# A change to a kernel

A Trainium2 kernel in raw Bass. Each change is traced through the code before it is run; then its result is given, and at the end why.

## The inputs

From the reference program:

~~~python
D_MODEL = 1024
BATCH = 1
SEQ = 1024
DEPTH = 1
DEC_BATCH = 1
DEC_SEQ = 64
PAST_LEN = 2048
CHUNK = 64
SB_HEADS = 16
SB_HEAD_DIM = 64
SB_WIDTH = SB_HEADS * SB_HEAD_DIM
SB_BLOCK = 128
GM_GROUPS = 8
GM_GROUP_DIM = 128
GM_WIDTH = GM_GROUPS * GM_GROUP_DIM
GM_CHUNK = 128
D_FF = 2816
CONV_WIDTH = 3
EPS = 1e-6
IN_WIDTH = 2 * GM_WIDTH + 3 * SB_WIDTH
kernel_name = "hybrid_stream_gmlp_stickbreak_convffn"
_drawn_inputs = setup_inputs
def setup_inputs(seed: int = 0) -> dict:
    key = jax.random.key(seed)
    ks = jax.random.split(key, 32)
    f32 = jnp.float32
    def nrm(k, shape, scale):
        return jax.random.normal(k, shape, f32) * scale
    def gain(k, shape):
        return 1.0 + 0.02 * jax.random.normal(k, shape, f32)
    L = DEPTH
    return {
        "x_prompt": nrm(ks[0], (BATCH, SEQ, D_MODEL), 1.0),
        "x_sample": nrm(ks[1], (DEC_BATCH, DEC_SEQ, D_MODEL), 1.0),
        "cache_sb_k": nrm(ks[2], (L, DEC_BATCH, PAST_LEN, SB_HEADS, SB_HEAD_DIM), 1.0),
        "cache_sb_v": nrm(ks[3], (L, DEC_BATCH, PAST_LEN, SB_HEADS, SB_HEAD_DIM), 1.0),
        "state_ffn_conv": nrm(ks[4], (L, DEC_BATCH, CONV_WIDTH - 1, 2 * D_FF), 1.0),
        "g_pre_mix": gain(ks[5], (L, D_MODEL)),
        "w_in": nrm(ks[6], (L, D_MODEL, IN_WIDTH), D_MODEL ** -0.5),
        "ln_v_g": gain(ks[7], (L, GM_WIDTH)),
        "ln_v_b": nrm(ks[8], (L, GM_WIDTH), 0.02),
        "w_s": nrm(ks[9], (L, GM_GROUPS, GM_CHUNK, GM_CHUNK), 0.5 * GM_CHUNK ** -0.5),
        "b_s": gain(ks[10], (L, GM_GROUPS, GM_CHUNK)),
        "w_gate": nrm(ks[11], (L, D_MODEL, 2 * D_MODEL), D_MODEL ** -0.5),
        "b_gate": nrm(ks[12], (L, 2 * D_MODEL), 0.01),
        "w_branch_a": nrm(ks[13], (L, GM_WIDTH, D_MODEL), GM_WIDTH ** -0.5),
        "w_branch_b": nrm(ks[14], (L, SB_WIDTH, D_MODEL), SB_WIDTH ** -0.5),
        "w_o": nrm(ks[15], (L, D_MODEL, D_MODEL), D_MODEL ** -0.5),
        "g_post_mix": gain(ks[16], (L, D_MODEL)),
        "g_pre_ffn": gain(ks[17], (L, D_MODEL)),
        "w_up": nrm(ks[18], (L, D_MODEL, 2 * D_FF), D_MODEL ** -0.5),
        "w_conv": nrm(ks[19], (L, CONV_WIDTH, 2 * D_FF), CONV_WIDTH ** -0.5),
        "b_conv": nrm(ks[20], (L, 2 * D_FF), 0.02),
        "w_down": nrm(ks[21], (L, D_FF, D_MODEL), D_FF ** -0.5),
        "g_post_ffn": gain(ks[22], (L, D_MODEL)),
    }
def setup_inputs(seed=0):
    import zlib
    import numpy as np
    out = dict(_drawn_inputs(seed))
    spreads = {}
    factors = {'ln_v_g': 22.955,
     'ln_v_b': 24.162,
     'b_s': 5.163,
     'b_gate': 8.0,
     'g_post_mix': 3.481,
     'g_pre_ffn': 2.776,
     'b_conv': 3.462,
     'g_post_ffn': 49.63,
     'cache_sb_k': 3.872}
    for name, (base, spread) in spreads.items():
        noise = np.random.default_rng([zlib.crc32(name.encode()), seed]).standard_normal(out[name].shape)
        drawn = base * np.exp(spread * noise) if base else spread * noise
        out[name] = __import__('jax').numpy.asarray(drawn.astype(out[name].dtype))
    for name, factor in factors.items():
        out[name] = (out[name] * factor).astype(out[name].dtype)
    return out
~~~

## The kernel

This version passes the check below. Parts that the changes do not touch are left out, as marked.

~~~python
from contextlib import ExitStack
import concourse.bass as bass
from concourse import mybir
from concourse.alu_op_type import AluOpType as ALU
ACT = mybir.ActivationFunctionType
F32 = mybir.dt.float32
F32R = mybir.dt.float32r
I32 = mybir.dt.int32
P = 128
D = 1024
KT = D // P
SEQ, DEC, PAST = 1024, 64, 2048
# ... lines 13 to 15 left out
FF = 2816
FT = FF // P
GAP = 2
COLS = GAP + SEQ + GAP + DEC
NCH = 3
CH = COLS // NCH
# ... lines 22 to 27 stand in the diff
def rows(m):
    return P if m < TILES - 1 else DEC
def col(m):
    return GAP + m * P if m < TILES - 1 else SCOL
class Place:
    def __init__(self, nc, start, size):
        self.nc, self.at, self.end = nc, start, start + size
    def __call__(self, name, shape, dtype=F32):
        size = 4
        for n in shape[1:]:
            size *= n
        t = self.nc.alloc_sbuf_tensor_at(name, shape, dtype, offset=self.at)
        self.at += (size + 31) // 32 * 32
        assert self.at <= self.end, (name, self.at - self.end)
        return t
class Sems:
    def __init__(self, nc, stack, phase):
        self.nc, self.phase, self.known = nc, phase, {}
        stack.callback(self.give_back)
# ... lines 47 to 49 left out
    def __call__(self, name):
        if name not in self.known:
            self.known[name] = self.nc.alloc_semaphore(f"{self.phase}_{name}")
        return self.known[name]
class Chain:
    def __init__(self, eng, sem, start=0):
        self.eng, self.sem, self.n = eng, sem, start
    def step(self, ins):
        self.n += 1
        ins.then_inc(self.sem, 1)
# ... lines 60 to 65 stand in the diff
        self.hi = place(f"{phase}_w_hi", [P, slots, SLOT], F32R)
# ... lines 67 to 74 stand in the diff
    def split_one(self, pool, n, uses, slot, parity):
        pool.wait_ge(self.raw_ready[parity], (uses + 1) * 16)
        hold(pool, self.passed)
        self.nc.gpsimd.tensor_scalar(self.hi[:, slot, :], self.raw[:, parity, :], 1.0, 0.0,
                                     ALU.mult, ALU.add).then_inc(self.split, 1)
        pool.wait_ge(self.split, n * 2 + (self.CREDIT + 1))
        self.nc.gpsimd.tensor_tensor(self.lo[:, slot, :], self.raw[:, parity, :],
                                     self.hi[:, slot, :].bitcast(F32), ALU.subtract).then_inc(self.split, 1)
    def ready(self, pe, n):
        pe.wait_ge(self.split, n * 2 + (self.CREDIT + 2))
def hold(eng, passed):
    eng.sem_inc(passed)
def three_passes(nc, out, stat_hi, stat_lo, mov_hi, mov_lo, first, last):
    nc.tensor.matmul(out, stat_hi, mov_lo, start=first, stop=False)
# ... lines 89 to 106 left out
def build_layer(nc, a, o):
    base = (nc.sbuf_base + 63) // 64 * 64
    small = Place(nc, base, 3072)
    region = COLS * KT * 4 * 2
    r0 = base + 3072
    r1 = r0 + region
    rf = r1 + region
    f_size = nc.sbuf_usable_end - rf
    ident = small("ident", [P, P])
    par = small("par", [P, 512])
    def dram(name, shape):
        return nc.dram_tensor(name, shape, F32, kind="Internal").ap()
    u_dram = dram("u_scratch", (SEQ + DEC, D))
    q_dram = dram("q_scratch", (SEQ + DEC, D))
    ta_dram = dram("ta_scratch", (KT, P, COLS))
    gb_dram = dram("gb_scratch", (KT, P, COLS))
    x2_dram = dram("x2_scratch", (SEQ + DEC, D))
    def pair_of(name, start):
        pl = Place(nc, start, region)
        return pl(name + "_hi", [P, KT, COLS], F32R), pl(name + "_lo", [P, KT, COLS], F32R)
    hT = pair_of("hT", r0)
    yaT = pair_of("yaT", r1)
    ybT = pair_of("ybT", r0)
    mgT = pair_of("mergedT", r1)
    v_tok = nc.alloc_sbuf_tensor_at("v_tok", [P, TILES, D], F32, offset=rf)
    v_bytes = TILES * D * 4
    phase_project(nc, a, o, ident, par, hT, v_tok, u_dram, q_dram, r1, region, rf + v_bytes, f_size - v_bytes)
    phase_gating(nc, a, o, ident, par, v_tok, yaT, u_dram, rf + v_bytes, f_size - v_bytes)
    phase_gates(nc, a, par, hT, yaT, ta_dram, gb_dram, rf, f_size)
    phase_prompt_attention(nc, o, ident, ybT, q_dram, r1, region + f_size)
    phase_sample_attention(nc, a, o, ident, ybT, q_dram, r1, region + f_size)
    phase_merge(nc, a, ybT, mgT, ta_dram, gb_dram, rf, f_size)
    phase_output(nc, a, ident, mgT, x2_dram, r0, region, rf, f_size)
    phase_ffn(nc, a, o, ident, par, mgT, x2_dram, r0, region, rf, f_size)
def phase_project(nc, a, o, ident, par, hT, v_tok, u_dram, q_dram, r1, r1_size, rf, rf_size):
    w_in = a["w_in"][0].rearrange("(k p) c -> p k c", p=P)
    with ExitStack() as ctx:
        s = Sems(nc, ctx, "p1")
        f = Place(nc, rf, rf_size)
        ring_place = Place(nc, r1, r1_size)
        ring = Weights(nc, s, "p1", 8, f, ring_place)
        par_rows = ring_place("par_rows", [P, 4, P])
        g_row = f("g_pre_row", [P, D])
        lng = f("ln_g_row", [P, D])
        lnb = f("ln_b_row", [P, D])
        stage = f("stage", [P, 3, 512])
        ss = f("ss", [P, TILES])
        rstd = f("rstd", [P, TILES])
        tmp = f("rs_tmp", [P, TILES])
        stats = f("stats", [P, 2, 6])
        mv = f("mean_var", [P, TILES, 2])
        psA = ctx.enter_context(nc.psum_tensor("p1_psA", [P, 2, KT, P], F32))
        psB = ctx.enter_context(nc.psum_tensor("p1_psB", [P, 3, 512], F32))
        psP = ctx.enter_context(nc.psum_tensor("p1_psP", [P, 512], F32))
        x_tok = nc.alloc_sbuf_tensor_at("x_tok", [P, TILES, D], F32, offset=rf - TILES * D * 4)
        NM = 5
        NORM = 3
        with nc.Block() as block:
            @block.sync
            def _(sp):
                for m in range(TILES):
                    if m == NORM:
                        sp.dma_start(g_row[:, :], a["g_pre_mix"].to_broadcast([P, D])).then_inc(s("g_ready"), 16)
# ... lines 170 to 176 left out
            def _(pool):
                ring.start_pool(pool)
                nc.gpsimd.memset(ident[:], 0.0).then_inc(s("ident"), 1)
                pool.wait_ge(s("ident"), 1)
                nc.gpsimd.affine_select(out=ident[:], in_=ident[:], compare_op=ALU.not_equal, fill=1.0, base=0,
                                        pattern=[[-1, P]], channel_multiplier=1).then_inc(s("ident"), 1)
# ... lines 183 to 188 left out
            def _(pe):
                pe.sem_inc(s("proj_ready"), 2 * TILES)
                pe.wait_ge(s("ident"), 2)
# ... lines 192 to 206 left out
                with pe.Fori(0, NM) as i:
                    for c in range(2):
                        ring.ready(pe, i * 8 + 4 * c + 3)
                        for m in range(TILES):
                            n = c * TILES + m
                            pe.wait_ge(s("proj_free"), i * 2 * TILES + n + 1)
                            for k in range(KT):
                                slot, at = 4 * c + k // 2, (k % 2) * 512
# ... lines 215 to 220 left out
            def _(act):
                act.sem_inc(s("proj_free"), 3)
                for b in range(3):
                    act.sem_inc(s(f"stage_free{b}"), 16)
# ... lines 225 to 233 left out
                act.dma_start(lng[:, :], a["ln_v_g"].to_broadcast([P, D])).then_inc(s("ln_ready"), 16)
                act.dma_start(lnb[:, :], a["ln_v_b"].to_broadcast([P, D])).then_inc(s("ln_ready"), 16)
                act.wait_ge(s("ss_zero"), 1)
                def hi(m):
                    act.wait_ge(s("h_turned"), m + 1)
                    nc.scalar.activation(hT[0][:, :, col(m):col(m) + rows(m)], psA[:, m % 2, :, 0:rows(m)],
                                         ACT.Copy).then_inc(s("hT_hi"), 1)
# ... lines 241 to 283 left out
            def _(dve):
# ... lines 285 to 287 left out
                nc.vector.sem_inc(s("ss_zero"), 1)
                ch.step(clear_gaps(nc, nc.vector, *hT))
                def lo(m):
                    c = slice(col(m), col(m) + rows(m))
                    dve.wait_ge(s("hT_hi"), m + 1)
                    nc.vector.tensor_tensor(hT[1][:, :, c], psA[:, m % 2, :, 0:rows(m)], hT[0][:, :, c].bitcast(F32),
                                            ALU.subtract).then_inc(s("hT_lo"), 1)
                for m in range(TILES):
# ... lines 296 to 302 left out
                    nc.vector.scalar_tensor_tensor(out=x_tok[0:r, m, :], in0=x_tok[0:r, m, :], scalar=rstd[0:r, m:m + 1],
                                                   in1=g_row[0:r, :], op0=ALU.mult, op1=ALU.mult).then_inc(s("h_ready"), 1)
# ... lines 305 to 309 left out
                nc.vector.tensor_copy(par[:], psP[:]).then_inc(s("par_copied"), 1)
# ... lines 311 to 320 left out
                for m in range(TILES):
# ... lines 322 to 324 left out
                    nc.vector.scalar_tensor_tensor(out=v_tok[0:r, m, :], in0=v_tok[0:r, m, :], scalar=rstd[0:r, m:m + 1],
                                                   in1=lnb[0:r, :], op0=ALU.mult, op1=ALU.add).then_inc(s("v_normed"), 1)
def phase_gating(nc, a, o, ident, par, v_tok, yaT, u_dram, rf, rf_size):
    with ExitStack() as ctx:
# ... lines 329 to 336 left out
        with nc.Block() as block:
# ... lines 338 to 376 left out
            def _(act):
                act.wait_ge(s("ws_turned"), 1)
                nc.scalar.activation(wsT[:], psT[:, 0], ACT.Copy).then_inc(s("wsT_ready"), 1)
                for m in range(TILES):
                    act.wait_ge(s("ya_turned"), m + 1)
                    nc.scalar.activation(yaT[0][:, :, col(m):col(m) + rows(m)], psT[:, m % 2, :, 0:rows(m)],
                                         ACT.Copy).then_inc(s("yaT_hi"), 1)
            @block.vector
            def _(dve):
                clear_gaps(nc, nc.vector, *yaT).then_inc(s("gaps"), 1)
                def lo(m):
                    c = slice(col(m), col(m) + rows(m))
                    dve.wait_ge(s("yaT_hi"), m + 1)
                    nc.vector.tensor_tensor(yaT[1][:, :, c], psT[:, m % 2, :, 0:rows(m)], yaT[0][:, :, c].bitcast(F32),
                                            ALU.subtract).then_inc(s("yaT_lo"), 1)
                for m in range(TILES):
# ... lines 393 to 397 left out
                    nc.vector.tensor_tensor(ya[0:r, m % 2, :].rearrange("p (g c) -> p g c", g=GROUPS),
                                            psM[0:r, m % 2, :].rearrange("p (g c) -> p g c", g=GROUPS), bias,
                                            ALU.add).then_inc(s("biased"), 1)
                    dve.wait_ge(s("biased"), m + 1)
                    dve.wait_ge(s(f"u_ready{m % 2}"), 16 * (m // 2 + 1))
                    nc.vector.tensor_tensor(ya[0:r, m % 2, :], ya[0:r, m % 2, :], u[0:r, m % 2, :],
                                            ALU.mult).then_inc(s("ya_ready"), 1)
                    if m >= 1:
                        lo(m - 1)
                lo(TILES - 1)
def feature_product(nc, pe, out, ring, slot, act_pair):
    for ch in range(NCH):
        c = slice(ch * CH, (ch + 1) * CH)
        for k in range(KT):
            w = slice(k * P, (k + 1) * P)
            last = three_passes(nc, out[:, ch, 0:CH], ring.hi[:, slot, w], ring.lo[:, slot, w],
                                act_pair[0][:, k, c], act_pair[1][:, k, c], k == 0, k == KT - 1)
    return last
def by_chunks(t):
    return t.rearrange("p (n c) -> p n c", n=NCH)
def phase_gates(nc, a, par, hT, yaT, ta_dram, gb_dram, rf, rf_size):
    w_gate = a["w_gate"][0].rearrange("(k p) c -> p k c", p=P)
    w_a = a["w_branch_a"][0].rearrange("(k p) c -> p k c", p=P)
    with ExitStack() as ctx:
        s = Sems(nc, ctx, "p3")
        f = Place(nc, rf, rf_size)
        ring = Weights(nc, s, "p3", 6, f, f)
        ga = f("g_a", [P, COLS])
        gb = f("g_b", [P, COLS])
        ps = ctx.enter_context(nc.psum_tensor("p3_ps", [P, 2, 4, 512], F32))
        with nc.Block() as block:
            @block.sync
            def _(sp):
                with sp.Fori(0, KT // 2) as i:
                    for n in range(6):
                        kind, j = n % 3, i * 2 * P + (n // 3) * P
                        src = w_a[:, :, bass.ds(j, P)] if kind == 2 else w_gate[:, :, bass.ds(j + kind * D, P)]
                        ring.load(sp, i * 6 + n, n % 2, src, KT)
            @block.gpsimd
            def _(pool):
                ring.start_pool(pool)
                with pool.Fori(0, KT // 2) as i:
# ... lines 440 to 443 left out
            def _(pe):
                pe.sem_inc(s("product"), 6)
# ... lines 446 to 452 left out
            def _(act):
                act.sem_inc(s("ta_stored"), 16)
                act.sem_inc(s("gb_stored"), 16)
                with act.Fori(0, KT // 2) as i:
                    for u in range(2):
                        act.wait_ge(s("product"), i * 6 + (3 * u + 7))
                        act.wait_ge(s("ta_stored"), (i * 2 + (u + 1)) * 16)
                        nc.scalar.activation(by_chunks(ga[:, :]), ps[:, (3 * u) % 2, 0:NCH, 0:CH], ACT.Sigmoid,
                                             bias=par[:, bass.ds(i * 2 + (PAR["b_gate"] + u), 1)]).then_inc(s("gate"), 1)
                        act.wait_ge(s("product"), i * 6 + (3 * u + 8))
                        act.wait_ge(s("gb_stored"), (i * 2 + (u + 1)) * 16)
                        nc.scalar.activation(by_chunks(gb[:, :]), ps[:, (3 * u + 1) % 2, 0:NCH, 0:CH], ACT.Sigmoid,
                                             bias=par[:, bass.ds(i * 2 + (PAR["b_gate"] + KT + u), 1)]).then_inc(s("gate"), 1)
# ... lines 466 to 469 left out
                act.wait_ge(s("ta_stored"), 16 * (KT + 1))
                act.wait_ge(s("gb_stored"), 16 * (KT + 1))
            @block.vector
            def _(dve):
                dve.sem_inc(s("ps_free"), 2)
                with dve.Fori(0, KT // 2) as i:
                    for u in range(2):
                        dve.wait_ge(s("gate"), i * 4 + (2 * u + 1))
                        nc.vector.sem_inc(s("ps_free"), 1)
                        dve.wait_ge(s("gate"), i * 4 + (2 * u + 2))
                        nc.vector.sem_inc(s("ps_free"), 1)
                        dve.wait_ge(s("product"), i * 6 + (3 * u + 9))
                        nc.vector.tensor_tensor(by_chunks(ga[:, :]), ps[:, (3 * u + 2) % 2, 0:NCH, 0:CH],
                                                by_chunks(ga[:, :]), ALU.mult).then_inc(s("ta_ready"), 1)
                        dve.wait_ge(s("ta_ready"), i * 2 + (u + 1))
                        nc.vector.sem_inc(s("ps_free"), 1)
def phase_prompt_attention(nc, o, ident, ybT, q_dram, start, size):
    QT = SEQ // P
    STEPS = 2 * QT
    SCAN_LAG, WEIGH_LAG, TURN_LAG, AV_LAG = 1, 2, 3, 4
    ORDER = (0,1,3,5,7,6,4,2)
# ... lines 491 to 494 left out
    with ExitStack() as ctx:
# ... lines 496 to 533 left out
        with nc.Block() as block:
# ... lines 535 to 548 left out
            def _(pe):
# ... lines 550 to 557 left out
                def z(p, u):
                    i, par = ORDER[u % QT], u // QT
# ... lines 560 to 579 left out
                def av(p, u):
                    i, par = ORDER[u % QT], u // QT
                    g1 = groups_before(u + 1)
                    pe.wait_ge(s("aT_lo"), p * NG + (g1 + 2))
                    pe.wait_ge(s("v_split"), p * 4 + (2 * par + 2))
# ... lines 585 to 606 left out
                pe.sem_inc(s("av"), 2)
# ... lines 608 to 611 left out
            def _(act):
                def prep_hi(h, piece, par):
# ... lines 614 to 616 left out
                    nc.scalar.activation(dst, psP[:].rearrange("p t c -> p (t c)"), ACT.Copy).then_inc(s("prep_hi"), 1)
# ... lines 618 to 623 left out
                def split_hi(p, u):
# ... lines 625 to 627 left out
                    for g in range((i + 4) // 4):
                        n = min(4, i + 1 - 4 * g)
                        act.wait_ge(s("turned"), p * NG + (g0 + g + 1))
                        nc.scalar.activation(aT[:, u % 2, 4 * g:4 * g + n, 0, :], psT[:, (g0 + g) % 2, 0:n, :],
                                             ACT.Copy).then_inc(s("aT_hi"), 1)
                def y_low_rows(p, u):
                    act.wait_ge(s("av"), p * STEPS + (u + 3))
                    nc.scalar.activation(ytmp[:, u % 2, :], psY[64:128, 0:256], ACT.Copy).then_inc(s("y_low"), 1)
                def y_hi(p):
                    act.wait_ge(s("y"), (p + 1) * STEPS)
                    nc.scalar.activation(ybT[0][:, bass.ds(p, 1), GAP:GAP + SEQ].rearrange("p o c -> p (o c)"), yb[:, :],
                                         ACT.Copy).then_inc(s("yb_hi"), 1)
# ... lines 640 to 660 left out
                act.sem_inc(s("beta"), 2)
# ... lines 662 to 665 left out
            def _(pool):
                def split_v_hi(p, par, after):
# ... lines 668 to 671 left out
                    nc.gpsimd.tensor_scalar(v2[:, par, :, 0, :], raw_v[:, :, par * DH:(par + 1) * DH], 1.0, 0.0,
                                            ALU.mult, ALU.add).then_inc(s("v_split"), 1)
                def split_v_lo(h, par):
                    pool.wait_ge(s("v_split"), h * 2 + 1)
                    nc.gpsimd.tensor_tensor(v2[:, par, :, 1, :], raw_v[:, :, par * DH:(par + 1) * DH], v2[:, par, :, 0, :].bitcast(F32),
                                            ALU.subtract).then_inc(s("v_split"), 1)
# ... lines 678 to 687 left out
                def weigh(p, u):
# ... lines 689 to 691 left out
                    nc.gpsimd.tensor_tensor(wt[:, u % 8, 0:n - 1], wt[:, u % 8, 0:n - 1], rest[:, u % 2, 1:n],
                                            ALU.mult).then_inc(s("weights"), 1)
# ... lines 694 to 710 left out
                pool.sem_inc(s("weights"), 2)
# ... lines 712 to 715 left out
            def _(dve):
# ... lines 717 to 722 left out
                def prep_lo(h, piece, par):
# ... lines 724 to 727 left out
                    if which:
                        nc.vector.tensor_tensor(qT[64:128, par, c], flat[64:128, :], qT[64:128, par, c].bitcast(F32),
                                                ALU.subtract).then_inc(s("prep_lo"), 1)
# ... lines 731 to 748 left out
                def y_sum(p, u, wait_yb):
                    i, par = ORDER[u % QT], u // QT
# ... lines 751 to 793 left out
                dve.sem_inc(s("prep_lo"), 1)
                dve.sem_inc(s("scanned"), 4)
                dve.sem_inc(s("aT_lo"), 2)
                dve.sem_inc(s("y_first"), 1)
# ... lines 798 to 803 left out
def phase_sample_attention(nc, a, o, ident, ybT, q_dram, start, size):
# ... lines 805 to 815 left out
    with ExitStack() as ctx:
# ... lines 817 to 854 left out
        with nc.Block() as block:
            @block.sync
            def _(sp):
                def load(t, b, n):
                    c = bass.ds(t * P, P)
                    dst, sem = ((raw_k[:, b], f"raw_k{b}"), (raw_v, "raw_v"))[n]
                    past, new = caches[n]
                    sp.dma_start(dst[:, 0:TK - 1, :], past[:, :, c]).then_inc(s(sem), 16)
                    sp.dma_start(dst[0:DEC, TK - 1, :], new[:, c]).then_inc(s(sem), 16)
                    if not n:
                        sp.dma_start(raw_q[:, b, :], q_dram[SEQ:SEQ + DEC, c]).then_inc(s(sem), 16)
# ... lines 866 to 879 left out
            def _(pe):
                def bank_free(t, i):
                    before = [(t - 1, j) for j in range(len(ITEMS))] + [(t, j) for j in range(i)]
                    for at, j in reversed(before):
                        if j % BANKS == i % BANKS and has(at, ITEMS[j][0]) and (fixed(t) or i >= BANKS or ITEMS[j][0] == "K"):
                            kind, g = ITEMS[j]
                            pe.wait_ge(s(f"{kind}_lo"), count(at, kind, g) + (G if kind == "A" else 0))
# ... lines 887 to 907 left out
                def z(t, b, g):
# ... lines 909 to 914 left out
                    at = 0
# ... lines 916 to 946 left out
                pe.sem_inc(s("av"), 2)
                bodies(pe, step)
            @block.scalar
            def _(act):
# ... lines 951 to 978 left out
                def step(t, b):
# ... lines 980 to 986 left out
                    if has(t, "A"):
                        act.wait_ge(s("av"), t + 2)
                        nc.scalar.activation(ytmp[:], psY[:, P:2 * P], ACT.Copy).then_inc(s("y_low"), 1)
                        act.wait_ge(s("y_sum"), t * 2 + 2)
                        nc.scalar.activation(ybT[0][:, bass.ds(t - 1, 1), SCOL:COLS].rearrange("p o c -> p (o c)"), yb[:],
                                             ACT.Copy).then_inc(s("yb_hi"), 1)
                act.wait_ge(s("cleared"), 1)
                act.sem_inc(s("beta"), 2)
                bodies(act, step)
            @block.gpsimd
            def _(pool):
# ... lines 998 to 1012 left out
                pool.sem_inc(s("v_split"), 2)
# ... lines 1014 to 1031 left out
            def _(dve):
# ... lines 1033 to 1050 left out
                def scan(t, b):
# ... lines 1052 to 1054 left out
                    nc.vector.tensor_tensor(wt[:, b, new], wt[:, b, new], seen[:, 0, :], ALU.mult).then_inc(s("masked"), 1)
# ... lines 1056 to 1059 left out
                def weigh(t, b):
                    dve.wait_ge(s("masked"), t * 2 + 2)
                    dve.wait_ge(s("scanned"), t + 2)
                    nc.vector.tensor_tensor(wt[:, b, 0:KEYS - 1], wt[:, b, 0:KEYS - 1], rest[:, 1:KEYS],
                                            ALU.mult).then_inc(s("weights"), 1)
                def step(t, b):
# ... lines 1066 to 1073 left out
                    if has(t, "A"):
                        dve.wait_ge(s("y_low"), t)
                        for h in (slice(0, 64), slice(64, 128)):
                            nc.vector.tensor_tensor(yb[h, :], psY[h, h], ytmp[h, h], ALU.add).then_inc(s("y_sum"), 1)
                        dve.wait_ge(s("yb_hi"), t)
                        nc.vector.tensor_tensor(ybT[1][:, bass.ds(t - 1, 1), SCOL:COLS].rearrange("p o c -> p (o c)"), yb[:],
                                                ybT[0][:, bass.ds(t - 1, 1), SCOL:COLS].rearrange("p o c -> p (o c)").bitcast(F32),
                                                ALU.subtract).then_inc(s("yb_lo"), 1)
                dve.wait_ge(s("seen"), 6)
                dve.sem_inc(s("scanned"), 1)
                dve.sem_inc(s("weights"), 1)
                dve.sem_inc(s("A_lo"), G)
                dve.sem_inc(s("y_sum"), 2)
                nc.vector.memset(q_hi[:].bitcast(F32), 0.0)
                nc.vector.memset(q_lo[:].bitcast(F32), 0.0).then_inc(s("cleared"), 1)
                bodies(dve, step)
def phase_merge(nc, a, ybT, mgT, ta_dram, gb_dram, rf, rf_size):
    w_b = a["w_branch_b"][0].rearrange("(k p) c -> p k c", p=P)
    with ExitStack() as ctx:
        s = Sems(nc, ctx, "p6")
        f = Place(nc, rf, rf_size)
        ring = Weights(nc, s, "p6", 4, f, f)
        ta = f("p6_ta", [P, 2, COLS])
        gb = f("p6_gb", [P, 2, COLS])
        ps = ctx.enter_context(nc.psum_tensor("p6_ps", [P, 2, 4, 512], F32))
        U = 4
        with nc.Block() as block:
            @block.sync
            def _(sp):
                with sp.Fori(0, KT // U) as i:
                    for n in range(U):
                        ring.load(sp, i * U + n, n % 2, w_b[:, :, bass.ds(i * U * P + n * P, P)], KT)
            @block.gpsimd
            def _(pool):
                ring.start_pool(pool)
                with pool.Fori(0, KT // U) as i:
                    for n in range(U):
                        pool.wait_ge(s("product"), i * U + (n + 1))
                        ring.split_one(pool, i * U + n, i * 2 + n // 2, n, n % 2)
            @block.tensor
            def _(pe):
                pe.sem_inc(s("product"), U)
                with pe.Fori(0, KT // U) as i:
                    for n in range(U):
                        ring.ready(pe, i * U + n)
                        pe.wait_ge(s("gated"), i * U + (n + 1))
                        feature_product(nc, pe, ps[:, n % 2], ring, n, ybT).then_inc(s("product"), 1)
            @block.scalar
            def _(act):
                act.sem_inc(s("merged_hi"), 2)
                with act.Fori(0, KT // U) as i:
                    for n in range(U):
# ... lines 1126 to 1130 left out
                        nc.scalar.activation(mgT[0][:, bass.ds(j, 1), GAP:COLS].rearrange("p o c -> p (o c)"), ta[:, n % 2, GAP:COLS],
                                             ACT.Copy).then_inc(s("merged_hi"), 1)
            @block.vector
            def _(dve):
                dve.sem_inc(s("gated"), 2)
                dve.sem_inc(s("merged_lo"), 2)
                with dve.Fori(0, KT // U) as i:
                    for n in range(U):
# ... lines 1139 to 1142 left out
                        nc.vector.tensor_tensor(g, ps[:, n % 2, 0:NCH, 0:CH], g, ALU.mult).then_inc(s("gated"), 1)
                        dve.wait_ge(s("gated"), i * U + (n + 3))
                        dve.wait_ge(s(f"ta_ready{n % 2}"), (i * (U // 2) + (n // 2 + 1)) * 16)
                        nc.vector.tensor_tensor(ta[:, n % 2, :], ta[:, n % 2, :], gb[:, n % 2, :], ALU.add).then_inc(s("merged"), 1)
                        dve.wait_ge(s("merged"), i * U + (n + 1))
                        dve.wait_ge(s("merged_hi"), i * U + (n + 3))
                        nc.vector.tensor_tensor(mgT[1][:, bass.ds(j, 1), GAP:COLS].rearrange("p o c -> p (o c)"), ta[:, n % 2, GAP:COLS],
                                                mgT[0][:, bass.ds(j, 1), GAP:COLS].rearrange("p o c -> p (o c)").bitcast(F32),
# ... lines 1151 to 1172 stand in the diff
        ps = ctx.enter_context(nc.psum_tensor("p7_ps", [P, 2, D], F32))
        psT = ctx.enter_context(nc.psum_tensor("p7_psT", [P, 2, KT, P], F32))
        with nc.Block() as block:
            @block.sync
            def _(sp):
# ... lines 1178 to 1185 stand in the diff
                    if m >= 2:
                        sp.wait_ge(s("x2_ready"), m - 1)
                    src = a["x_prompt"][0, m * P:(m + 1) * P, :] if m < TILES - 1 else a["x_sample"][0]
# ... lines 1189 to 1194 stand in the diff
                pool.wait_ge(s("x2_stored0"), 16 * 5)
                pool.wait_ge(s("x2_stored1"), 16 * 4)
            @block.tensor
            def _(pe):
                def product(m):
                    for c in range(2):
                        if m >= 2 and c == 0:
                            pe.wait_ge(s("y_scaled"), m - 1)
                        for k in range(KT):
                            slot, at = 4 * c + k // 2, (k % 2) * 512
                            if m == 0 and k % 2 == 0:
                                pe.wait_ge(s("w_lo"), slot + 1)
                            last = three_passes(
                                nc, ps[0:rows(m), m % 2, c * 512:(c + 1) * 512], mgT[0][:, k, col(m):col(m) + rows(m)],
# ... lines 1209 to 1211 left out
                def turn(m):
# ... lines 1213 to 1215 left out
                    for k in range(KT):
                        last = nc.tensor.transpose(psT[:, m % 2, k, 0:rows(m)], h2[0:rows(m), m % 2, k * P:(k + 1) * P],
                                                   ident[0:rows(m), 0:rows(m)])
# ... lines 1219 to 1225 left out
            @block.scalar
            def _(act):
                def hi(m):
                    act.wait_ge(s("h2_turned"), m + 1)
                    nc.scalar.activation(h2T[0][:, :, col(m):col(m) + rows(m)], psT[:, m % 2, :, 0:rows(m)],
# ... lines 1231 to 1237 stand in the diff
                    act.wait_ge(s("product"), m + 1)
                    if m >= 2:
                        act.wait_ge(s("h2_ready"), m - 1)
                    nc.scalar.activation(junk[0:r, :], ps[0:r, m % 2, :], ACT.Square,
                                         accum_out=ss[0:r, m % 2, 0:1]).then_inc(s("squares"), 1)
                    act.wait_ge(s("squares"), 2 * m + 1)
                    if m >= LAG:
                        hi(m - LAG)
                    act.wait_ge(s("x2_ready"), m + 1)
                    nc.scalar.activation(junk[0:r, :], y[0:r, m % 2, :], ACT.Square,
                                         accum_out=ss[0:r, m % 2, 1:2]).then_inc(s("squares"), 1)
                    act.wait_ge(s("squares"), 2 * m + 2)
                for m in range(TILES - LAG, TILES):
                    hi(m)
            @block.vector
# ... lines 1253 to 1259 stand in the diff
                ch.step(clear_gaps(nc, nc.vector, *h2T))
                dve.wait_ge(s("g_ready"), 32)
                def lo(m):
                    c = slice(col(m), col(m) + rows(m))
                    dve.wait_ge(s("h2T_hi"), m + 1)
                    nc.vector.tensor_tensor(h2T[1][:, :, c], psT[:, m % 2, :, 0:rows(m)], h2T[0][:, :, c].bitcast(F32),
                                            ALU.subtract).then_inc(s("h2T_lo"), 1)
                for m in range(TILES):
                    r, b = rows(m), m % 2
                    dve.wait_ge(s("squares"), 2 * m + 1)
                    rsqrt_steps(nc, ch, ss[0:r, b, 0:1], rstd[0:r, b, 0:1], tmp[0:r, b, 0:1], 1.0 / D)
                    if m >= 2:
                        dve.wait_ge(s(f"x2_stored{b}"), 16 * (m // 2))
                    nc.vector.scalar_tensor_tensor(out=y[0:r, b, :], in0=ps[0:r, b, :], scalar=rstd[0:r, b, 0:1],
                                                   in1=g_post[0:r, :], op0=ALU.mult, op1=ALU.mult).then_inc(s("y_scaled"), 1)
                    dve.wait_ge(s("y_scaled"), m + 1)
                    dve.wait_ge(s(f"x_ready{b}"), 16 * (m // 2 + 1))
                    nc.vector.tensor_tensor(y[0:r, b, :], y[0:r, b, :], x[0:r, b, :], ALU.add).then_inc(s("x2_ready"), 1)
                    if m >= LAG:
                        lo(m - LAG)
                    dve.wait_ge(s("squares"), 2 * m + 2)
                    rsqrt_steps(nc, ch, ss[0:r, b, 1:2], rstd[0:r, b, 1:2], tmp[0:r, b, 1:2], 1.0 / D)
                    if m >= 2:
                        dve.wait_ge(s("h2_turned"), m - 1)
                    nc.vector.scalar_tensor_tensor(out=h2[0:r, b, :], in0=y[0:r, b, :], scalar=rstd[0:r, b, 1:2],
                                                   in1=g_ffn[0:r, :], op0=ALU.mult, op1=ALU.mult).then_inc(s("h2_ready"), 1)
                for m in range(TILES - LAG, TILES):
                    lo(m)
def phase_ffn(nc, a, o, ident, par, h2T, x2_dram, r0, r0_size, rf, rf_size):
    w_up = a["w_up"][0].rearrange("(k p) c -> p k c", p=P)
    w_down = a["w_down"][0].rearrange("(f p) c -> f p c", p=P)
    SHARES = 2 * TILES
# ... lines 1292 to 1302 stand in the diff
        x = [r_("p8_up_gate", [P, COLS]), r_("p8_up_val", [P, COLS])]
        cv = [r_("p8_conv_gate", [P, COLS]), f_("p8_conv_val", [P, COLS])]
        tails = f_("p8_tails", [P, 4, 2 * FT])
        tail_rows = f_("p8_tail_rows", [2 * FT, 4, P])
        ss = r_("p8_ss", [P, TILES])
        rstd = r_("p8_rstd", [P, TILES])
        tmp = r_("p8_tmp", [P, TILES])
        r1 = r0 + r0_size
        x2 = nc.alloc_sbuf_tensor_at("p8_x2", [P, TILES, D], F32, offset=r1)
        g_row = nc.alloc_sbuf_tensor_at("p8_g_row", [P, D], F32, offset=r1 + TILES * D * 4)
        junk = nc.alloc_sbuf_tensor_at("p8_squares", [P, D], F32, offset=r1 + (TILES + 1) * D * 4)
        psU = ctx.enter_context(nc.psum_tensor("p8_psU", [P, BANKS, 512], F32))
        psD = ctx.enter_context(nc.psum_tensor("p8_psD", [P, BANKS, 512], F32))
        state = par[:, PAR["state0"]:PAR["state0"] + 4 * FT].rearrange("p (j t) -> p j t", j=2)
# ... lines 1317 to 1324 left out
                step(i * 2, 0, False)
                step(i * 2 + 1, 1, False)
            tail(FT - 1, 1)
        with nc.Block() as block:
# ... lines 1329 to 1338 stand in the diff
                    sp.dma_start(x2[0:rows(m), m, :], x2_dram[m * P:m * P + rows(m), :]).then_inc(s("x2_ready"), 16)
                sp.dma_start(g_row[:], a["g_post_ffn"].to_broadcast([P, D])).then_inc(s("x2_ready"), 16)
                sp.wait_ge(s("tail_rows"), 1)
                for j in range(4):
# ... lines 1343 to 1348 left out
                        sp.wait_ge(s("pool_added"), m - m // 3 + 1)
                    dst = o["y_prompt"][0, m * P:(m + 1) * P, :] if m < TILES - 1 else o["y_sample"][0]
                    sp.dma_start(dst, x2[0:rows(m), m, :]).then_inc(s("stored"), 16)
                sp.wait_ge(s("stored"), 16 * (TILES + 4))
# ... lines 1353 to 1366 stand in the diff
                        pool.wait_ge(s("scaled"), m + 1)
                        nc.gpsimd.tensor_tensor(x2[0:rows(m), m, :], x2[0:rows(m), m, :], acc[0:rows(m), m, :],
                                                ALU.add).then_inc(s("pool_added"), 1)
            @block.tensor
            def _(pe):
                def up(f, b):
                    for kind in range(2):
                        ring.ready(pe, f * 3 + kind)
                        slot = 3 * b + kind
                        for c in range(NCH):
                            pe.wait_ge(s("up_taken"), f * CHUNKS + (kind * NCH + c + 1))
                            cols = slice(c * CH, (c + 1) * CH)
                            for k in range(KT):
# ... lines 1380 to 1383 left out
                def down(f, b):
# ... lines 1385 to 1387 left out
                    for m in range(TILES):
                        r, c = rows(m), slice(col(m), col(m) + rows(m))
                        for h in range(2):
# ... lines 1391 to 1393 left out
                            three_passes(nc, psD[0:r, share_bank(b, n), :], hid_hi[:, c], hid_lo[:, c], ring.hi[:, slot, w],
                                         ring.lo[:, slot, w], True, True).then_inc(s("share"), 1)
# ... lines 1396 to 1399 left out
                pe.sem_inc(s("up"), 2 * CHUNKS)
                pe.sem_inc(s("share"), 2 * SHARES)
# ... lines 1402 to 1408 left out
            def _(act):
                def step(f, b, first):
                    for kind in range(2):
                        for c in range(NCH):
# ... lines 1413 to 1416 left out
                            nc.scalar.activation(x[kind][:, c * CH:(c + 1) * CH], psU[:, up_bank(b, kind, c), 0:CH],
                                                 ACT.Copy).then_inc(s("up_taken"), 1)
# ... lines 1419 to 1423 left out
                        at = kind * FT
                        nc.scalar.activation(cv[kind][:, GAP:COLS], x[kind][:, GAP:COLS], ACT.Identity,
                                             scale=par[:, bass.ds(f + (PAR["w_conv2"] + at), 1)],
                                             bias=par[:, bass.ds(f + (PAR["b_conv"] + at), 1)]).then_inc(s("conv_begun"), 1)
# ... lines 1428 to 1430 left out
                    nc.scalar.activation(hid_hi[:, GAP:COLS], cv[0][:, GAP:COLS], ACT.Copy).then_inc(s("hid_hi"), 1)
                act.sem_inc(s("up_taken"), BANKS)
                bodies(act, step, lambda f, b: None)
                act.wait_ge(s("tails_turned"), 1)
                nc.scalar.activation(tail_rows[:], psU[0:2 * FT, 0, :].rearrange("p (j c) -> p j c", j=4), ACT.Copy).then_inc(s("tail_rows"), 1)
# ... lines 1436 to 1441 left out
            def _(dve):
                def add_share(f, b):
                    for m in range(TILES):
                        for h in range(2):
# ... lines 1446 to 1448 left out
                            nc.vector.tensor_tensor(acc[0:r, m, w], psD[0:r, share_bank(b, n), :], acc[0:r, m, w],
                                                    ALU.add).then_inc(s("added"), 1)
                def convolve(f, kind):
                    at, xk, ck = kind * FT, x[kind], cv[kind]
                    dve.wait_ge(s("conv_begun"), f * 2 + (kind + 1))
                    nc.vector.tensor_copy(tails[:, 0:2, bass.ds(f + at, 1)], xk[:, GAP + SEQ - 2:GAP + SEQ].unsqueeze(2))
                    nc.vector.tensor_copy(tails[:, 2:4, bass.ds(f + at, 1)], xk[:, LAST - 2:LAST].unsqueeze(2)).then_inc(s("tails"), 1)
                    nc.vector.tensor_copy(xk[:, GAP + SEQ:SCOL].unsqueeze(2), state[:, :, bass.ds(f + at, 1)]).then_inc(s("history"), 1)
# ... lines 1457 to 1466 left out
                def step(f, b, first):
# ... lines 1468 to 1473 left out
                    nc.vector.tensor_tensor(cv[0][:, GAP:COLS], cv[0][:, GAP:COLS], cv[1][:, GAP:COLS], ALU.mult).then_inc(s("hid"), 1)
                    dve.wait_ge(s("hid_hi"), f + 1)
                    nc.vector.tensor_tensor(hid_lo[:, GAP:COLS], cv[0][:, GAP:COLS], hid_hi[:, GAP:COLS].bitcast(F32),
                                            ALU.subtract).then_inc(s("hid_lo"), 1)
                dve.sem_inc(s("conv"), 2)
                dve.sem_inc(s("hid"), 1)
                dve.sem_inc(s("hid_lo"), 1)
                dve.sem_inc(s("added"), BANKS)
# ... lines 1482 to 1489 left out
                for m in range(TILES):
                    r = rows(m)
                    nc.vector.scalar_tensor_tensor(out=acc[0:r, m, :], in0=acc[0:r, m, :], scalar=rstd[0:r, m:m + 1],
                                                   in1=g_row[0:r, :], op0=ALU.mult, op1=ALU.mult).then_inc(s("scaled"), 1)
                    if m % 3 == 2:
                        dve.wait_ge(s("scaled"), m + 1)
                        nc.vector.tensor_tensor(x2[0:r, m, :], x2[0:r, m, :], acc[0:r, m, :], ALU.add).then_inc(s("dve_added"), 1)
# ... lines 1497 to 1520 left out
~~~

## The check

Each version is built for the chip and then run in the instruction-level simulator with its race detector on. The run must end, and the outputs must be finite and agree with the reference within bounds. A version can fail by a data race, a semaphore race, a deadlock, NaN or inf, wrong values, a read of memory that it has not written, or a refusal by the build. The simulator fills memory that was never written with NaN and refuses most reads of bytes that still belong to an earlier tile.

## Change 1, to the kernel above

~~~diff
--- before.py
+++ after.py
@@ -22,6 +22,7 @@
 SCOL = GAP + SEQ + GAP
 TILES = SEQ // P + 1
 SLOT = 1024
+FFN_SLOTS = 6
 EPS = 1e-6
 SCALE = DH ** -0.5
 RSQRT_MAGIC = float(0x5F3759DF)
@@ -60,6 +61,7 @@
         self.eng.wait_ge(self.sem, self.n)
 class Weights:
     CREDIT = 4
+    AHEAD = 2
     def __init__(self, nc, s, phase, slots, raw_place, place):
         self.nc, self.slots = nc, slots
         self.raw = raw_place(f"{phase}_w_raw", [P, 2, SLOT])
@@ -67,8 +69,11 @@
         self.lo = place(f"{phase}_w_lo", [P, slots, SLOT], F32R)
         self.raw_ready = [s("raw_ready0"), s("raw_ready1")]
         self.split, self.passed = s("weights_split"), s("split_passed")
-    def start_pool(self, pool):
-        pool.sem_inc(self.split, self.CREDIT)
+    def start_pool(self, pool, ahead=0):
+        pool.sem_inc(self.split, self.CREDIT + 2 * ahead)
+    def start_ahead(self, sp):
+        for sem in self.raw_ready:
+            sp.sem_inc(sem, 16)
     def load(self, sp, n, parity, src, tiles):
         sp.wait_ge(self.split, n * 2 + 2)
         sp.dma_start(self.raw[:, parity, :].rearrange("p (k c) -> p k c", k=tiles), src).then_inc(self.raw_ready[parity], 16)
@@ -1151,22 +1156,33 @@
                                                 ALU.subtract).then_inc(s("merged_lo"), 1)
 def phase_output(nc, a, ident, mgT, x2_dram, r0, r0_size, rf, rf_size):
     w_o = a["w_o"][0].rearrange("(k p) c -> p k c", p=P)
+    w_up = a["w_up"][0].rearrange("(k p) c -> p k c", p=P)
     h2T = mgT
     RAW = 4
     LAG = 2
     with ExitStack() as ctx:
         s = Sems(nc, ctx, "p7")
-        f = Place(nc, rf, rf_size)
+        AHEAD, SLOT_BYTES = Weights.AHEAD, SLOT * 4
+        raw_end = rf + 2 * SLOT_BYTES
+        lo_at = raw_end + FFN_SLOTS * SLOT_BYTES
+        next_raw = nc.alloc_sbuf_tensor_at("p7_next_raw", [P, 2, SLOT], F32, offset=rf)
+        next_hi = nc.alloc_sbuf_tensor_at("p7_next_hi", [P, AHEAD, SLOT], F32R, offset=raw_end)
+        next_lo = nc.alloc_sbuf_tensor_at("p7_next_lo", [P, AHEAD, SLOT], F32R, offset=lo_at)
+        first_free = raw_end + AHEAD * SLOT_BYTES
+        g = Place(nc, first_free, lo_at - first_free)
+        first_free = lo_at + AHEAD * SLOT_BYTES
+        f = Place(nc, first_free, rf + rf_size - first_free)
         w = Place(nc, r0, r0_size)
         w_hi = w("p7_w_hi", [P, 8, SLOT], F32R)
         w_lo = w("p7_w_lo", [P, 8, SLOT], F32R)
         g_post = f("g_post_row", [P, D])
         g_ffn = f("g_ffn_row", [P, D])
-        x = f("p7_x", [P, 2, D])
+        x = g("p7_x", [P, 2, D])
         y = f("p7_y", [P, 2, D])
         h2 = f("p7_h2", [P, 2, D])
         junk = f("p7_squares", [P, D])
-        w_raw = f("p7_w_raw", [P, RAW, SLOT])
+        own_raw = g("p7_w_raw", [P, RAW - 2, SLOT])
+        w_raw = [next_raw[:, 0, :], next_raw[:, 1, :], own_raw[:, 0, :], own_raw[:, 1, :]]
         ss = f("p7_ss", [P, 2, 2])
         rstd = f("p7_rstd", [P, 2, 2])
         tmp = f("p7_tmp", [P, 2, 2])
@@ -1178,8 +1194,13 @@
                 for n in range(8):
                     if n >= RAW:
                         sp.wait_ge(s("w_lo"), n - RAW + 1)
-                    sp.dma_start(w_raw[:, n % RAW, :].rearrange("p (k c) -> p k c", k=2),
+                    sp.dma_start(w_raw[n % RAW].rearrange("p (k c) -> p k c", k=2),
                                  w_o[:, 2 * (n % 4):2 * (n % 4) + 2, (n // 4) * 512:(n // 4 + 1) * 512]).then_inc(s(f"raw_ready{n % RAW}"), 16)
+                for n in range(AHEAD):
+                    if n == 0:
+                        sp.wait_ge(s("w_lo"), RAW + AHEAD)
+                    sp.dma_start(next_raw[:, n, :].rearrange("p (k c) -> p k c", k=KT),
+                                 w_up[:, :, n * FF:n * FF + P]).then_inc(s(f"next_ready{n}"), 16)
                 sp.dma_start(g_post[:], a["g_post_mix"].to_broadcast([P, D])).then_inc(s("g_ready"), 16)
                 sp.dma_start(g_ffn[:], a["g_pre_ffn"].to_broadcast([P, D])).then_inc(s("g_ready"), 16)
                 for m in range(TILES):
@@ -1189,6 +1210,12 @@
                     sp.dma_start(x[0:rows(m), m % 2, :], src).then_inc(s(f"x_ready{m % 2}"), 16)
             @block.gpsimd
             def _(pool):
+                for n in range(AHEAD):
+                    pool.wait_ge(s(f"next_ready{n}"), 16)
+                    nc.gpsimd.tensor_scalar(next_hi[:, n, :], next_raw[:, n, :], 1.0, 0.0, ALU.mult, ALU.add).then_inc(s("next_split"), 1)
+                    pool.wait_ge(s("next_split"), 2 * n + 1)
+                    nc.gpsimd.tensor_tensor(next_lo[:, n, :], next_raw[:, n, :], next_hi[:, n, :].bitcast(F32),
+                                            ALU.subtract).then_inc(s("next_split"), 1)
                 for m in range(TILES):
                     pool.wait_ge(s("x2_ready"), m + 1)
                     pool.dma_start(x2_dram[m * P:m * P + rows(m), :], y[0:rows(m), m % 2, :]).then_inc(s(f"x2_stored{m % 2}"), 16)
@@ -1231,7 +1258,7 @@
                                          ACT.Copy).then_inc(s("h2T_hi"), 1)
                 for n in range(8):
                     act.wait_ge(s(f"raw_ready{n % RAW}"), 16 * (n // RAW + 1))
-                    nc.scalar.activation(w_hi[:, n, :], w_raw[:, n % RAW, :], ACT.Copy).then_inc(s("w_hi"), 1)
+                    nc.scalar.activation(w_hi[:, n, :], w_raw[n % RAW], ACT.Copy).then_inc(s("w_hi"), 1)
                 act.wait_ge(s("ss_set"), 1)
                 for m in range(TILES):
                     r = rows(m)
@@ -1253,7 +1280,7 @@
             def _(dve):
                 for n in range(8):
                     dve.wait_ge(s("w_hi"), n + 1)
-                    nc.vector.tensor_tensor(w_lo[:, n, :], w_raw[:, n % RAW, :], w_hi[:, n, :].bitcast(F32),
+                    nc.vector.tensor_tensor(w_lo[:, n, :], w_raw[n % RAW], w_hi[:, n, :].bitcast(F32),
                                             ALU.subtract).then_inc(s("w_lo"), 1)
                 ch = Chain(dve, s("dve_chain"))
                 nc.vector.memset(ss[:], 1.0).then_inc(s("ss_set"), 1)
@@ -1292,11 +1319,12 @@
     CHUNKS = 2 * NCH
     BANKS = 4
     LAST = SCOL + DEC
+    AHEAD = Weights.AHEAD
     with ExitStack() as ctx:
         s = Sems(nc, ctx, "p8")
         f_ = Place(nc, rf, rf_size)
         r_ = Place(nc, r0, r0_size)
-        ring = Weights(nc, s, "p8", 6, f_, f_)
+        ring = Weights(nc, s, "p8", FFN_SLOTS, f_, f_)
         acc = r_("p8_acc", [P, TILES, D])
         hid_hi = r_("p8_hid_hi", [P, COLS], F32R)
         hid_lo = r_("p8_hid_lo", [P, COLS], F32R)
@@ -1329,10 +1357,11 @@
             @block.sync
             def _(sp):
                 def step(f, b, first):
-                    for kind in range(3):
+                    for kind in range(AHEAD if first else 0, 3):
                         src = (w_up[:, :, bass.ds(f * P + kind * FF, P)] if kind < 2
                                else w_down[bass.ds(f, 1), :, :].rearrange("o p (k c) -> (o p) k c", k=KT))
                         ring.load(sp, f * 3 + kind, (3 * b + kind) % 2, src, KT)
+                ring.start_ahead(sp)
                 bodies(sp, step, lambda f, b: None)
                 sp.wait_ge(s("up"), CHUNKS * (FT + 2))
                 for m in range(TILES):
@@ -1353,14 +1382,14 @@
             @block.gpsimd
             def _(pool):
                 def step(f, b, first):
-                    for kind in range(3):
+                    for kind in range(AHEAD if first else 0, 3):
                         if kind < 2:
                             pool.wait_ge(s("up"), f * CHUNKS + (kind + 1) * NCH)
                         else:
                             pool.wait_ge(s("share"), f * SHARES + SHARES)
                         n = 3 * b + kind
                         ring.split_one(pool, f * 3 + kind, (f - b) * 3 // 2 + n // 2, n, n % 2)
-                ring.start_pool(pool)
+                ring.start_pool(pool, AHEAD)
                 bodies(pool, step, lambda f, b: None)
                 for m in range(TILES):
                     if m % 3 != 2:
~~~

### Trace

1. Hunks in order.
- `FFN_SLOTS = 6` and `Weights.AHEAD = 2`: constants.
- `start_pool` credits `split` by `CREDIT + 2 * ahead`. New `start_ahead` adds 16 to `raw_ready0` and `raw_ready1`.
- `phase_output` layout: new tensors `p7_next_raw`, `p7_next_hi`, `p7_next_lo`. Places `g` and `f` are carved round them, `x` and `own_raw` go to `g`, and `w_raw` becomes a list of four views.
- p7 sync: `w_o` loads use the list. Two new `w_up` loads go into `next_raw`, signalling `next_ready0/1`.
- p7 gpsimd: two hi/lo splits on `next_split`.
- p7 scalar and vector: reads use `w_raw[n % RAW]`.
- p8: the ring uses `FFN_SLOTS`. Sync and gpsimd skip kinds 0 and 1 when `first`, and call `start_ahead` and `start_pool(pool, AHEAD)`.

2. Layout, in bytes from `rf`, with `SLOT_BYTES` = 4096.
- `next_raw` 0..8192; `raw_end` = 8192; `next_hi` 8192..16384.
- `g` 16384..32768; `lo_at` = 8192 + 24576 = 32768; `next_lo` 32768..40960; `f` from 40960.
- `g` holds `x` (8192) and `own_raw` (8192): 16384 of 16384, and `assert self.at <= self.end` holds with equality.
- `f` holds `g_post` 4096, `g_ffn` 4096, `y` 8192, `h2` 8192, `junk` 4096 and 3 × 32, which is 28768 and ends at 69728.

The limit: `COLS` = 1092, `region` = 69888, `rf` = base + 3072 + 139776 = base + 142848. `sbuf_base` and `sbuf_usable_end` are not printed. The Trainium skill, "SBUF — State Buffer", gives about 208 KiB (212992) usable on trn2, which leaves about 70144 for `f_size`. A cross-check from p8's `f_`, whose allocations the diff leaves unchanged: ring 8192 + 24576 + 24576 = 57344, `p8_conv_val` 4384 after rounding, `tails` 4·44·4 = 704, `tail_rows` 2048, total 64480. That proves only 64480. `phase_project` needs `v_bytes` 36864 + raw 8192 + 3 × 4096 + `stage` 6144 + small tiles, about 63800. So 69728 is the largest printed demand, about 400 bytes under the estimate. It fits on the estimate, thinly.

3. Do the p7 addresses match the p8 ring? `Weights(nc, s, "p8", FFN_SLOTS, f_, f_)` is the first allocation from `f_`: raw at 0..8192, `hi` at 8192..32768, `lo` at 32768..57344. Slots 0 and 1 of `hi` are 8192..16384 and of `lo` 32768..40960, exactly `next_hi` and `next_lo`. Sources: `w_up[:, :, n * FF:n * FF + P]` equals `bass.ds(f * P + kind * FF, P)` at f = 0, with the same `k=KT` arrangement. The bytes are right.

4. Reuse of `next_raw` in p7. `w_raw[0]` carries n = 0 and 4, `w_raw[1]` carries n = 1 and 5. The last readers are the ACT copy and the DVE subtract of n = 4, 5. The prefetch waits `sp.wait_ge(s("w_lo"), RAW + AHEAD)` = 6, reached when the subtract of n = 5 completes. Each subtract follows `dve.wait_ge(s("w_hi"), n + 1)`, so the ACT reads are covered too. Both prefetch DMAs issue after this wait. n = 6, 7 use `own_raw`, which the prefetch does not touch. Closed by that wait.

5. Can that wait hang? `w_lo` = 6 needs `raw_ready0` = 32 and `raw_ready1` = 32, from loads that sync issued earlier. The `g_ready` and `x` loads now come later, but the DVE loop over `w_lo` stands before `dve.wait_ge(s("g_ready"), 32)`. No cycle.

6. p7 gpsimd. n = 0: wait `next_ready0` ≥ 16, hi makes `next_split` 1, wait 1, lo makes 2. n = 1: wait `next_ready1`, hi makes 3, wait 3, lo makes 4. Each DMA has its own semaphore. Can the wait for 3 be met by other increments? It needs three, and only lo0 and hi1 can follow hi0, so all are included. The operands are SBUF, with the same dtypes and forms as `split_one`; no PSUM is involved. Nothing waits for `next_split` = 4 in p7; the phase ends with pool waiting on `x2_stored0/1`. The end of the block and `give_back` are not printed. Every phase hands data over at that boundary, for example `h2T_lo` tile 8, whose last increment has no printed waiter either.

7. Is `split_one` missing something here? It has `hold(pool, self.passed)` between its wait on `raw_ready` and its first instruction. The new p7 code has none. There the hold only raises `passed`, on which no printed line waits. `next_ready{n}` is incremented once and waited once at the full 16, so no second increment can meet the wait.

8. p8 `split` counts. Start 8. `ready(pe, n)` waits 2n + 6: n = 0 needs 6, n = 1 needs 8, both met by the credit, with data from p7. n = 2 needs 10. Split n = 2: hi makes 9, the wait is 2·2 + 5 = 9, lo makes 10. In the old code the count after split n was 4 + 2(n + 1), which is 10 at n = 2, so the counts agree. Last, n = 65 needs 136 = 8 + 2·64. `load` waits 2n + 2: n = 2 needs 6 and n = 3 needs 8, both met by the credit; n = 4 needs 10, the lo of n = 2, which frees raw parity 0. Consistent.

A wait for 6 against a single jump of 8: the old credit of 4 met `load` n = 0's wait for 2 by one jump, and here too only one increment can first satisfy it.

9. p8 `raw_ready`. `start_ahead` makes each 16. n = 2 has uses = 0 + 2 // 2 = 1 and waits 32 on parity 0: the credit plus load 2. f = 1, b = 1: n = 3, uses 1, parity 1, waits 32; n = 4, uses 2, waits 48; n = 5, uses 2, waits 48. f = 2: uses 3, n = 0, waits 64, being credit plus loads 2, 4, 6. The `sem_inc` runs on sync before its DMAs issue. Load 4 cannot fill the wait for 32, since it needs `split` = 10. A software increment and DMA completions on one semaphore also occur in `act.sem_inc(s("ta_stored"), 16)`.

10. Does `first` hold only for f = 0? The head of `bodies` is left out; the printed loop calls pass `False`, with f = 2i and 2i + 1, so the prologue would cover f = 0 and f = 1. If it passed `True` for f = 1 as well, loads 3 and 4 would be skipped and `ready` would hang at n = 3. The printed lines do not decide this.

11. Names. The PE reads `p8_w_hi` and `p8_w_lo` slots 0 and 1 at f = 0 in `up`. Who writes them under those names first? Split n = 0, 1 is now skipped; the next writes to those slots are at f = 2. The last writers of those bytes are `p7_next_hi` and `p7_next_lo`, different tensors. The check refuses most reads of bytes that still belong to an earlier tile. Does the passing code read across names? `h2T = mgT` and `phase_ffn(..., mgT, ...)` pass the same handle; `x_tok` and `v_tok` alias bytes, but each is written under its own name first. No printed line writes `p8_w_hi[:, 0]` before this read. The read is the first matmul of p8.

12. Weighing. Semaphores, addresses and ordering close in steps 3 to 9. Space is thin but fits on the estimate; a refusal there would come earlier but is only possible. Step 11 is met on every schedule: the first `up` product reads ring slots owned by p7 tensors. The forecast is a refused read of another tile's bytes, unless fixed-address tensors are exempt from that rule.

Verdict before the run: it reads memory that it has not written, or goes out of bounds (chance of passing: 35 in 100).

### Result

The version read memory that it had not written, or went out of bounds.

~~~text
RuntimeError: Attempt to read data for sbuf tensor p8_w_hi_9695 (id: 91) accessed memory that's potentially conflicting with
  - p7_next_hi_8398 (line 1169, 
~~~

## Trying a fix

Step 11 found this: the message's `p8_w_hi_9695` is the reader and `p7_next_hi_8398`, allocated at line 1169, holds the bytes; the list is cut there. Slots 0 and 1 of `lo` share the slip. Both phases need one handle for each half of the ring.

~~~diff
--- before.py
+++ after.py
@@ -142,6 +142,8 @@
     phase_sample_attention(nc, a, o, ident, ybT, q_dram, r1, region + f_size)
     phase_merge(nc, a, ybT, mgT, ta_dram, gb_dram, rf, f_size)
-    phase_output(nc, a, ident, mgT, x2_dram, r0, region, rf, f_size)
-    phase_ffn(nc, a, o, ident, par, mgT, x2_dram, r0, region, rf, f_size)
+    shared = [nc.alloc_sbuf_tensor_at(name, [P, FFN_SLOTS, SLOT], F32R, offset=rf + at * SLOT * 4)
+              for name, at in (("ffn_w_hi", 2), ("ffn_w_lo", 2 + FFN_SLOTS))]
+    phase_output(nc, a, ident, mgT, x2_dram, r0, region, rf, f_size, shared)
+    phase_ffn(nc, a, o, ident, par, mgT, x2_dram, r0, region, rf, f_size, shared)
 def phase_project(nc, a, o, ident, par, hT, v_tok, u_dram, q_dram, r1, r1_size, rf, rf_size):
     w_in = a["w_in"][0].rearrange("(k p) c -> p k c", p=P)
@@ -1155,5 +1157,5 @@
                                                 mgT[0][:, bass.ds(j, 1), GAP:COLS].rearrange("p o c -> p (o c)").bitcast(F32),
                                                 ALU.subtract).then_inc(s("merged_lo"), 1)
-def phase_output(nc, a, ident, mgT, x2_dram, r0, r0_size, rf, rf_size):
+def phase_output(nc, a, ident, mgT, x2_dram, r0, r0_size, rf, rf_size, shared):
     w_o = a["w_o"][0].rearrange("(k p) c -> p k c", p=P)
     w_up = a["w_up"][0].rearrange("(k p) c -> p k c", p=P)
@@ -1167,6 +1169,5 @@
         lo_at = raw_end + FFN_SLOTS * SLOT_BYTES
         next_raw = nc.alloc_sbuf_tensor_at("p7_next_raw", [P, 2, SLOT], F32, offset=rf)
-        next_hi = nc.alloc_sbuf_tensor_at("p7_next_hi", [P, AHEAD, SLOT], F32R, offset=raw_end)
-        next_lo = nc.alloc_sbuf_tensor_at("p7_next_lo", [P, AHEAD, SLOT], F32R, offset=lo_at)
+        next_hi, next_lo = shared
         first_free = raw_end + AHEAD * SLOT_BYTES
         g = Place(nc, first_free, lo_at - first_free)
@@ -1313,5 +1314,5 @@
                 for m in range(TILES - LAG, TILES):
                     lo(m)
-def phase_ffn(nc, a, o, ident, par, h2T, x2_dram, r0, r0_size, rf, rf_size):
+def phase_ffn(nc, a, o, ident, par, h2T, x2_dram, r0, r0_size, rf, rf_size, shared):
     w_up = a["w_up"][0].rearrange("(k p) c -> p k c", p=P)
     w_down = a["w_down"][0].rearrange("(f p) c -> f p c", p=P)
@@ -1326,4 +1327,5 @@
         r_ = Place(nc, r0, r0_size)
         ring = Weights(nc, s, "p8", FFN_SLOTS, f_, f_)
+        ring.hi, ring.lo = shared
         acc = r_("p8_acc", [P, TILES, D])
         hid_hi = r_("p8_hid_hi", [P, COLS], F32R)
~~~

Slots 0 and 1 are now written and read through one handle in both phases, at 8192 and 32768 past `rf`. No byte total or semaphore count moves. `p7_x` and `own_raw` still lie over slots 2 to 5 of the `hi` tensor, so the repair needs ownership kept by byte, not by whole tensor. The left-out head of `bodies` must pass `first` as true for f = 0 only. Both seem likely. Chance of passing: 80 in 100.

The patched version passed the check.

The pass shows that shared handles for both halves are enough. The message names only the `hi` half, and the `lo` half was not run alone, so its share in the fault is read from the code. The pass also shows that `p7_x` and `own_raw` over slots 2 to 5 of the `hi` tensor trouble no read, as the forecast needed. The forecast guessed at the left-out head of `bodies`. The patch gives up no overlap and adds no wait: the program does the same at the same addresses, and only the check's ownership changes. The patched version was not run on a chip.

## Why change 1 failed

The rule comes from the check and the message: most reads of bytes last written under another tensor are refused, even where both tensors were placed at the same fixed offset. Before the change, `split_one` wrote every slot under the ring's own name before `ring.ready` let the PE read it.

Only the checker objects to this fault: the offsets and the `w_up` sources agree, so a chip would find the intended weights there, given the ordering between phases, whose lines are left out (not run).

The trace in hindsight. Step 11 decided it.

The result settles step 12's doubt: fixed-address tensors are not exempt. The thin space of step 2 (69728 bytes) fits, since the build went through and the patched version keeps the same layout. Step 10 rested on the left-out head of `bodies`, and step 6 on the unprinted end of the block; the patched version keeps both unchanged and passes, which closes them for the simulator. Step 2's limit was an estimate.

To carry over. When a change prefetches data in one phase into bytes that a later phase reads, check that both phases use the same tensor handle; most reads of a second allocation at the same offset are refused by the simulator if they come before it is written under its own name.
